# A change to a kernel

A Trainium2 kernel in raw Bass. Each change is traced through the code before it is run; then its result is given, and at the end why.

## The inputs

From the reference program:

~~~python
D_MODEL = 1024
BATCH = 1
SEQ = 512
DEPTH = 1
N_HEADS = 8
HEAD_DIM = 64
ATTN_WIDTH = N_HEADS * HEAD_DIM
KV_RANK = 128
IDX_HEADS = 8
IDX_DIM = 64
TOPK_MAX = 256
Q_BLOCK = 128
CHUNK = 128
GMLP_GROUPS = 4
GMLP_GROUP_DIM = 128
GMLP_WIDTH = GMLP_GROUPS * GMLP_GROUP_DIM
NUM_BUCKETS = 32
MAX_DISTANCE = 128
N_GROUPS = 4
EXPERTS_PER_GROUP = 8
N_EXPERTS = N_GROUPS * EXPERTS_PER_GROUP
TOP_K_INNER = 2
D_FF_EXPERT = 256
EPS = 1e-6
IN_SIZES = (ATTN_WIDTH, KV_RANK, IDX_HEADS * IDX_DIM, IDX_DIM, IDX_HEADS, GMLP_WIDTH, GMLP_WIDTH, D_MODEL, D_MODEL)
IN_COLS = ATTN_WIDTH + KV_RANK + IDX_HEADS * IDX_DIM + IDX_DIM + IDX_HEADS + 2 * GMLP_WIDTH + 2 * D_MODEL
DEPTH_2 = 2
N_HEADS_2 = 16
ATTN_WIDTH_2 = N_HEADS_2 * HEAD_DIM
DILATED_PATTERNS = ((128, 1), (512, 4), (2048, 16))
N_GROUPS_2 = len(DILATED_PATTERNS)
FOX_Q_BLOCK = 128
ROT_DIM = HEAD_DIM // 4
ROPE_THETA = 500000.0
D_FF = -(-8 * D_MODEL // (3 * 256)) * 256
RMS_EPS = 1e-6
NEG_INF = -1e30
def setup_inputs(seed=0):
    out = dict(first_inputs(seed))
    for name, value in second_inputs(seed + 1).items():
        if name != "x":
            out[name + "_2"] = value
    return out
def setup_inputs(seed=0):
    import zlib
    import numpy as np
    out = dict(_drawn_inputs(seed))
    spreads = {}
    factors = {'kv_norm_g': 4.367,
     'ln_v_g': 8.0,
     'ln_v_b': 5.228,
     'b_spatial': 8.0,
     'norm1_g': 3.17,
     'router_expert_b': 2.69,
     'final_norm_g': 4.301,
     'a_norm_2': 8.0,
     'b_norm_2': 6.675,
     'final_norm_2': 7.146,
     'ffn_norm_2': 5.805}
    for name, (base, spread) in spreads.items():
        noise = np.random.default_rng([zlib.crc32(name.encode()), seed]).standard_normal(out[name].shape)
        drawn = base * np.exp(spread * noise) if base else spread * noise
        out[name] = __import__('jax').numpy.asarray(drawn.astype(out[name].dtype))
    for name, factor in factors.items():
        out[name] = (out[name] * factor).astype(out[name].dtype)
    return out
~~~

## The kernel

This version passes the check below. Parts that the changes do not touch are left out, as marked.

~~~python
import concourse.bass as bass
from concourse import mybir
from contextlib import ExitStack
F32 = mybir.dt.float32
F32R = mybir.dt.float32r
I32 = mybir.dt.int32
ALU = mybir.AluOpType
ACT = mybir.ActivationFunctionType
AXX = mybir.AxisListType.X
P = 128
T = 512
NT = T // P
D = 1024
KD = D // P
HALF = 512
HH = 8
DH = 64
NE = 32
NG = 4
EPG = NE // NG
FE = 256
# ... lines 22 to 26 left out
SCALE = DH ** -0.5
# ... lines 28 to 47 left out
B_PROJ = 17
B_WOUT = 21
B_DIL = 25
B_AOUT = 61
B_FFN = [65, 115]
B_FOX = 99
B_BOUT = 111
N_BLOCKS = 149
# ... lines 56 to 61 stand in the diff
    def at(name, kb, shape, dt=F32):
        return nc.alloc_sbuf_tensor_at(name, shape, dt, offset=int((kb + 16) * 1024))
    X = at("X", 1, [P, NT, D])
# ... lines 65 to 76 left out
    causal_r = small("causal_r", [P, P], F32R)
# ... lines 78 to 93 left out
    rsum = small("rsum", [P, 32])
    rinv = small("rinv", [P, 32])
# ... lines 96 to 105 left out
    h_high = at("h_high", 77, [P, KD, T], F32R)
    h_low = at("h_low", 93, [P, KD, T], F32R)
    AR = 109
    xn = at("xn", AR + 80, [P, NT, D])
# ... lines 110 to 112 left out
    PT = at("PT", AR + 94, [P, 2, T])
# ... lines 114 to 130 left out
    sc = at("sc", AR + 88, [P, 3, T])
# ... lines 132 to 177 left out
    qk = at("qk", AR, [P, 8, HALF])
    dqT = at("dqT", AR + 16, [P, 4, T])
    dkT = at("dkT", AR + 24, [P, 4, T])
    o_st = at("o_st", AR + 32, [P, NT, HALF])
    dV = at("dV", AR + 64, [P, 2, NT, HALF])
    rot = at("rot", AR + 40, [P, 4, 8, 8, 8])
    dsc = at("dsc", AR + 48, [P, 3, T])
    dPT = at("dPT", AR + 54, [P, 3, T])
    og = at("og", AR, [P, NT, 2, D])
    act_high = at("act_high", AR, [P, 8, T], F32R)
# ... lines 188 to 202 stand in the diff
    fz = at("fz", AR + 93.75, [P, NT, 16])
    fm = at("fm", AR + 94, [P, NT, 16])
    fe = at("fe", AR + 94.25, [P, NT, 16])
    c_tok = at("c_tok", AR + 94.5, [P, NT, 16])
    cT = at("cT", AR + 94.75, [16, T])
    d_band = nc.dram_tensor("d_band", [HH, P * BAND], F32, kind="Internal").ap()
    d_rows = nc.dram_tensor("d_rows", [2 * T, D], F32, kind="Internal").ap()
    d_y = nc.dram_tensor("d_y", [2 * T, D], F32, kind="Internal").ap()
    d_o = nc.dram_tensor("d_o", [2, T, D], F32, kind="Internal").ap()
    d_c = nc.dram_tensor("d_c", [16, T], F32, kind="Internal").ap()
    d_lse = nc.dram_tensor("d_lse", [3, T, 16], F32, kind="Internal").ap()
    bank = [ctx.enter_context(nc.psum_tensor(f"bank{i}", [P, 512], F32)) for i in range(8)]
    G = bank[0:4]
# ... lines 216 to 234 left out
    block_used = sem("block_used")
# ... lines 236 to 270 left out
    at_scores = sem("at_scores")
    at_read = sem("at_read")
    at_max = sem("at_max")
    at_prob = sem("at_prob")
    at_turned = sem("at_turned")
    at_copied = sem("at_copied")
    at_out = sem("at_out")
    at_done = sem("at_done")
# ... lines 279 to 363 left out
    fo_row = sem("fo_row")
    fo_row_stored = sem("fo_row_stored")
    fo_ncb = sem("fo_ncb")
    masks_made = sem("masks_made")
    ix_masked = sem("ix_masked")
    fo_out = sem("fo_out")
    fo_evac = sem("fo_evac")
    bo_out = sem("bo_out")
    bo_free = sem("bo_free")
# ... lines 373 to 381 left out
        return t[:, slot, :].rearrange("p (k n) -> p k n", k=k)
    TWO_NORMS = [(0, 0), (0, 1), (1, 0), (0, 2), (1, 1), (0, 3), (1, 2), (1, 3)]
    def first_head(q, heads):
# ... lines 385 to 393 stand in the diff
        return t[:, chunk, tile:T:NT]
    @block.sync
    def _(sp):
# ... lines 397 to 403 left out
        def load_wide(n, w, k0, col):
            dst = shaped(raw, n % 2, 4)
            load(n, n % 2, [(dst[:, 2 * i:2 * i + 2, :],
                             by_k(w)[:, k0 + 2 * i:k0 + 2 * i + 2, col:col + 512]) for i in range(2)])
        def load_tall(n, w, col):
            dst = shaped(raw, n % 2, 8)
            load(n, n % 2, [(dst[:, 4 * i:4 * i + 4, :],
                             by_k(w)[:, 4 * i:4 * i + 4, col:col + 256]) for i in range(2)])
        w_in = a["w_in"][0]
        for t in range(NT):
            sp.dma_start(X[:, t, :], a["x"][0, t * P:(t + 1) * P, :]).then_inc(tile_loaded[t], 16)
        sp.dma_start(cst[:, :], a["table"]).then_inc(cst_loaded, 16)
        sp.dma_start(ws_raw[:, :, :], a["w_spatial"][0].rearrange("g i j -> i g j")).then_inc(ws_loaded, 16)
        dst = shaped(raw, 0, 8)
# ... lines 418 to 420 left out
        for dst, src in ((onehot[:, :], a["buckets"]), (relb[:, :], a["rel_bias"])):
            sp.dma_start(dst, src).then_inc(band_vec_loaded, 16)
        for dst, src in ((lng[:, :], a["ln_v_g"]), (lnb[:, :], a["ln_v_b"])):
            sp.dma_start(dst, src.partition_broadcast(P)).then_inc(ln_loaded, 16)
# ... lines 425 to 436 left out
        sp.dma_start(bs_b[:, :, :].rearrange("p g i -> p (g i)"),
                     a["b_spatial"][0].rearrange("g i -> (g i)").partition_broadcast(P)).then_inc(bs_loaded, 16)
# ... lines 439 to 457 left out
        for half in range(2):
# ... lines 459 to 550 left out
        def ffn_loads(l):
            w_gu, w_dn = by_k(a["ffn_w_gu_2"][l]), a["ffn_w_down_2"][l]
            for r, chunks in enumerate(FF_ROUNDS):
# ... lines 554 to 561 left out
                for half in range(2):
                    for i in range(2):
                        n = n0 + chunks + 2 * half + i
                        k0, kn = FF_CHUNK[r] + 4 * i, min(4, chunks - 4 * i)
                        dst = shaped(raw, n % 2, 4)
                        src = by_k(w_dn)
                        load(n, n % 2, [(dst[:, k:k + kn // 2, :],
                                         src[:, k0 + k:k0 + k + kn // 2, 512 * half:512 * half + 512])
# ... lines 570 to 600 stand in the diff
            sp.wait_ge(nm_rows, 7 * NT + t + 1)
            sp.dma_start(a["out"][0, t * P:(t + 1) * P, :], xn[:, t, :]).then_inc(out_stored, 16)
        sp.wait_ge(out_stored, 16 * NT)
    @block.tensor
    def _(pe):
        def phase_mark():
            pe.drain().then_inc(phase_done, 1)
        def phase_end(k):
            phase_mark()
            pe.wait_ge(phase_done, 3 * k)
        def pass3(out, sta, mov, start, stop):
            pe.matmul(out, sta[0], mov[0], start=start, stop=False)
            pe.matmul(out, sta[0], mov[1], start=False, stop=False)
            return pe.matmul(out, sta[1], mov[0], start=False, stop=stop)
# ... lines 615 to 624 left out
        def weights(slot, k):
            return shaped(w_high, slot, k), shaped(w_low, slot, k)
        def block_ready(n):
            pe.wait_ge(low_done, n + 1)
# ... lines 629 to 637 left out
        def turn_norm(r, product):
            pe.wait_ge(nm_rows, NT * (r + 1))
            first = chunk[0]
            for c in range(KD + 2):
                if c >= 2:
                    pe.wait_ge(turn_free, first + c - 1)
# ... lines 644 to 646 left out
        def by_rows(n, mov_k, act, k0, kn, outs, free, done, start, stop, order=0):
            block_ready(n)
            wh, wl = weights(n % 2, mov_k)
# ... lines 650 to 662 left out
        hh = (h_high, h_low)
# ... lines 664 to 668 left out
        def tall(n, j0, before=None):
            block_ready(n)
            wh, wl = weights(n % 2, 8)
# ... lines 672 to 682 left out
        wh, wl = weights(0, 8)
# ... lines 684 to 707 left out
        for kh in range(2):
# ... lines 709 to 713 left out
        for qt in range(1, NT):
            for h in range(HH):
# ... lines 716 to 718 left out
                pe.matmul(SB[unit % 2][:, 0:(qt + 1) * P], qiT[rows, h // 2, qt * P:(qt + 1) * P],
                          kiT[rows, 0:(qt + 1) * P], start=True, stop=True).then_inc(ix_scores, 1)
# ... lines 721 to 723 left out
        with pe.Fori(0, 2) as it:
            for c in range(2):
                n = B_GATES + c
                pe.wait_ge(low_done, 2 * it + n + 1)
                wh, wl = weights(n % 2, 8)
                for m in range(2):
                    j = 20 + 2 * c + m
                    pe.wait_ge(in_evac, 4 * it + j - 7)
                    for k in range(KD):
                        cc = slice(m * P, (m + 1) * P)
# ... lines 734 to 748 left out
                                 start=True, stop=True)
            last.then_inc(gm_out, 1)
        for t in range(NT):
# ... lines 752 to 762 stand in the diff
                pe.matmul(S3[u % deep][:, 0:(qt + 1) * P], q_[rows, h // 2, qt * P:(qt + 1) * P],
                          k_[rows, h // 2, 0:(qt + 1) * P], start=True, stop=False)
                cols, adds = mask(qt, h)
                pe.matmul(S3[u % deep][:, cols], ident_r[:, :], adds, start=False, stop=True).then_inc(at_scores, 1)
            def turn_probs(u):
# ... lines 768 to 786 stand in the diff
                if u + deep < units:
                    scores(u + deep)
                if u >= 1:
                    times_values(u - 1)
# ... lines 791 to 800 stand in the diff
        def late_gate(i, k):
            j, n = 28 + i, B_GATES + 4 + i // 2
            if k == 0 and i % 2 == 0:
                block_ready(n)
            if k == 0 and i >= 2:
                pe.wait_ge(in_evac, j - 5)
            wh, wl = weights(n % 2, 8)
            cc = slice((i % 2) * P, (i % 2 + 1) * P)
            last = pass3(G[2 + i % 2][:, :], (wh[:, k, cc], wl[:, k, cc]),
                         (h_high[:, k, :], h_low[:, k, :]), k == 0, k == KD - 1)
            if k == KD - 1:
                last.then_inc(in_out, 1)
        def picked(qt, h):
            if h == 0:
                pe.wait_ge(ix_masked, qt + 1)
# ... lines 816 to 818 left out
        pe.wait_ge(at_done, NT)
        pe.wait_ge(at_copied, 32)
# ... lines 821 to 825 left out
        for b in range(4):
            block_ready(B_PROJ + b)
            wh, wl = weights((B_PROJ + b) % 2, 4)
            src0 = 0 if b % 2 == 0 else 4
            for m in range(4):
                if b:
                    pe.wait_ge(pj_free, 4 * (b - 1) + m + 1)
                for k in range(4):
                    cc = slice(m * P, (m + 1) * P)
# ... lines 835 to 838 left out
        def rows_out(n0, act, out, free, before=None):
# ... lines 840 to 1038 left out
        def swiglu(l):
            for r, chunks in enumerate(FF_ROUNDS):
# ... lines 1041 to 1045 left out
                def first_block(k):
# ... lines 1047 to 1050 left out
                    wh, wl = weights(n0 % 2, 8)
                    for m in range(2):
                        cc = slice(m * P, (m + 1) * P)
# ... lines 1054 to 1057 left out
                def up(i, peeled):
                    for c in range(1 if peeled else 0, 2):
                        pe.wait_ge(low_done, n0 + c + 1 + 2 * i)
                        wh, wl = weights((n0 + c) % 2, 8)
                        if not peeled or f0:
                            pe.wait_ge(ff_mul, f0 + c - 1 + 2 * i)
                        for m in range(2):
                            cc = slice(m * P, (m + 1) * P)
# ... lines 1066 to 1078 left out
                for half in range(2):
                    outs = bank[4:8] if half == 0 else bank[0:4]
                    for i in range(2):
                        n = n0 + chunks + 2 * half + i
                        kn = min(4, chunks - 4 * i)
                        if half == 0:
                            pe.wait_ge(ff_low, f0 + 4 * i + kn)
# ... lines 1086 to 1088 left out
        def first_fox(k):
            if k == 0:
                block_ready(B_FOX)
            wh, wl = weights(B_FOX % 2, 8)
            for m in range(2):
                cc = slice(m * P, (m + 1) * P)
                last = pass3(G[2 + m][:, :], (wh[:, k, cc], wl[:, k, cc]), (h_high[:, k, :], h_low[:, k, :]),
                             k == 0, k == KD - 1)
                if k == KD - 1:
                    last.then_inc(fo_out, 1)
        turn_norm(5, first_fox)
        pe.wait_ge(fo_lowd, 1)
        for t in range(NT):
# ... lines 1102 to 1176 stand in the diff
    @block.scalar
    def _(act):
        def phase_mark():
            act.drain().then_inc(phase_done, 1)
        def phase_end(k):
            phase_mark()
            act.wait_ge(phase_done, 3 * k)
        def split_high(n, slot, uses):
            act.wait_ge(raw_loaded[slot], 32 * uses)
            act.activation(w_high[:, slot, :], raw[:, slot, :], ACT.Copy).then_inc(high_done, 1)
        def ahead(n):
            if n + 2 < N_BLOCKS:
                split_high(n + 2, n % 2, (n + 2) // 2 + 1)
        halves = [0]
        def half_read():
            halves[0] += 1
            act.wait_ge(block_used, halves[0])
        def norm_tile(q, t, ready, count):
            act.wait_ge(ready, count)
            act.activation(xn[:, t, :], X[:, t, :], ACT.Square, accum_out=ss[:, t:t + 1]).then_inc(nm_squares, 1)
            act.wait_ge(nm_mean, q + 1)
            act.activation(rms[:, t:t + 1], msq[:, t:t + 1], ACT.Sqrt).then_inc(nm_root, 1)
        chunk = [0]
        def turned_high(dst, scale=None):
            m = chunk[0]
            chunk[0] += 1
            act.wait_ge(turned, m + 1)
            kw = {} if scale is None else {"scale": scale}
            act.activation(dst, TB[m % 2][:, :], ACT.Copy, **kw).then_inc(turn_high, 1)
# ... lines 1206 to 1210 left out
        for dst, v in vecs:
# ... lines 1212 to 1246 left out
        for qt in range(1, NT):
# ... lines 1248 to 1270 left out
        for m in range(4):
            act.wait_ge(kv_out, m + 1)
            act.activation(KT[:, m, :], G[m][:, :], ACT.Copy).then_inc(kv_copied, 1)
        phase_end(1)
# ... lines 1275 to 1306 stand in the diff
        for m in range(4):
            turned_high(h_high[:, m, :])
        phase_end(2)
        for b in range(4):
            act.wait_ge(pj_out, 4 * (b + 1))
            ahead(B_PROJ + b)
            if b % 2:
                for m in range(4):
                    c = 4 * (b // 2) + m
                    act.wait_ge(pj_sum, c + 1)
                    act.activation(merged_high[:, c, :], gates[:, c, :], ACT.Copy).then_inc(pj_high, 1)
# ... lines 1318 to 1334 left out
        act.activation(rt_split[:, :, 0:36], rt_raw[:, :, :], ACT.Copy).then_inc(rt_high_done, 1)
# ... lines 1336 to 1344 left out
        def up_part(ring, b, q):
            act.activation(up_high[:, b, :, FE * q:FE * q + FE], ring[:, q, :].rearrange("p (k n) -> p k n", k=KD),
                           ACT.Copy).then_inc(m_high, 1)
# ... lines 1348 to 1401 left out
        def empty_group(v, i):
            kind, t = divmod(i, NT)
# ... lines 1404 to 1417 left out
        for v in range(6):
# ... lines 1419 to 1423 left out
            units = NT * per_tile
            def copy(u):
                act.wait_ge(at_turned, unit0 + u + 1)
                act.activation(dPT[:, u % 3, :], TB[u % 2][:, :], ACT.Copy).then_inc(at_copied, 1)
# ... lines 1428 to 1451 left out
            act.wait_ge(at_prob, unit0 + units)
            if v:
                act.wait_ge(dl_lse_stored, 16 * v)
            act.activation(lse[:, :, :], rsum[:, :].rearrange("p (t h) -> p t h", h=HH), ACT.Ln).then_inc(dl_ln, 1)
# ... lines 1456 to 1463 left out
        def swiglu(l):
            for r, chunks in enumerate(FF_ROUNDS):
                n0 = B_FFN[l] + FF_BLOCK[r]
                f0 = 22 * l + FF_CHUNK[r]
                with act.Fori(0, chunks // 2) as i:
                    for c in range(2):
# ... lines 1470 to 1474 left out
                        act.activation(act_high[:, bass.ds(c + 2 * i, 1), :],
                                       gu[:, c, :].rearrange("p (o n) -> p o n", o=1), ACT.Copy).then_inc(ff_high, 1)
                for half in range(2):
                    n = n0 + chunks + 2 * half
                    half_read()
                    ahead(n)
                    if r == 2 and half:
                        for t in range(NT):
                            norm_tile(NT * (5 + 2 * l) + t, t, ff_down_free, (3 * l + r) * 8 + 4 + t + 1)
                    act.wait_ge(ff_down_out, (3 * l + r) * 8 + 4 * (half + 1))
                    ahead(n + 1)
        turned_norm(3)
        swiglu(0)
        phase_end(11)
# ... lines 1489 to 1538 stand in the diff
        phase_end(14)
    @block.vector
    def _(dve):
        def phase_mark():
            dve.drain().then_inc(phase_done, 1)
        def phase_end(k):
            phase_mark()
            dve.wait_ge(phase_done, 3 * k)
        steps = [0]
        def step(ins):
            steps[0] += 1
            ins.then_inc(dve_step, 1)
            dve.wait_ge(dve_step, steps[0])
        def mul(out, x, y):
            return dve.tensor_tensor(out=out, in0=x, in1=y, op=ALU.mult)
        def add(out, x, y):
            return dve.tensor_tensor(out=out, in0=x, in1=y, op=ALU.add)
# ... lines 1556 to 1559 left out
        def turned_low(dst, high, scale=None):
            m = chunk[0]
            chunk[0] += 1
            highs[0] += 1
            dve.wait_ge(turn_high, highs[0])
            if scale is None:
                last = sub(dst, TB[m % 2][:, :], high.bitcast(F32))
            else:
                last = dve.scalar_tensor_tensor(out=dst, in0=TB[m % 2][:, :], scalar=scale,
                                                in1=high.bitcast(F32), op0=ALU.mult, op1=ALU.subtract)
            last.then_inc(turn_free, 1)
# ... lines 1571 to 1575 left out
        def norm_tile(q, t, dst, wide=None, turned=False):
            dve.wait_ge(nm_squares, q + 1)
            dve.tensor_scalar(msq[:, t:t + 1], ss[:, t:t + 1], 1.0 / D, EPS, ALU.mult, ALU.add).then_inc(nm_mean, 1)
            dve.wait_ge(nm_root, q + 1)
            step(dve.reciprocal(rstd[:, t:t + 1], rms[:, t:t + 1]))
            if wide is None:
                last = dve.tensor_scalar(dst[:, t, :], X[:, t, :], rstd[:, t:t + 1], None, ALU.mult)
            elif turned:
                last = dve.scalar_tensor_tensor(out=dst[:, t, :].rearrange("p (k q) -> p q k", k=KD),
                                                in0=X[:, t, :].rearrange("p (q k) -> p q k", k=KD),
                                                scalar=rstd[:, t:t + 1],
                                                in1=wide[:, :].rearrange("p (q k) -> p q k", k=KD),
                                                op0=ALU.mult, op1=ALU.mult)
            else:
                last = dve.scalar_tensor_tensor(out=dst[:, t, :], in0=X[:, t, :], scalar=rstd[:, t:t + 1],
                                                in1=wide[:, :], op0=ALU.mult, op1=ALU.mult)
            last.then_inc(nm_rows, 1)
# ... lines 1593 to 1641 left out
        for qt in range(1, NT):
# ... lines 1643 to 1657 left out
        for qt in range(1, NT):
# ... lines 1659 to 1672 left out
        dve.tensor_scalar(msq[:, :], ss[:, :], 1.0 / HALF, EPS, ALU.mult, ALU.add).then_inc(ln_var, 1)
# ... lines 1674 to 1681 left out
        phase_end(1)
        dve.wait_ge(bs_loaded, 16)
        for g in range(4):
            dve.wait_ge(gm_out, g + 1)
            add(sc[:, 0, :].rearrange("p (c i) -> p c i", c=NT), G[g][:, :].rearrange("p (c i) -> p c i", c=NT),
# ... lines 1687 to 1702 stand in the diff
                    dve.wait_ge(at_turned, base + u - 2)
                dve.tensor_tensor_reduce(sc_[:, u % 3, 0:k], S3[u % deep][:, 0:k], bias(t, h, k), 1.0, -TAKEN,
# ... lines 1705 to 1715 stand in the diff
        step(dve.tensor_copy(h_high[:, 4:8, :], uT[:, :, :]))
        sub(h_low[:, 4:8, :], uT[:, :, :], h_high[:, 4:8, :].bitcast(F32)).then_inc(g_done, 1)
        for m in range(4):
            turned_low(h_low[:, m, :], h_high[:, m, :])
        phase_end(2)
        for b in range(4):
            for m in range(4):
# ... lines 1723 to 1725 left out
                mul(g, G[m][:, :], g).then_inc(pj_free, 1)
# ... lines 1727 to 1732 left out
        def onto_x(out, free, r, wide=None):
            for half in range(2):
                for t in range(NT):
                    dve.wait_ge(out, 4 * half + t + 1)
# ... lines 1737 to 1766 left out
        groups = logit[:, :, 0:NG]
# ... lines 1768 to 1777 left out
        step(dve.scalar_tensor_tensor(out=el2[:, :, :], in0=oh[:, 0, :, :], scalar=NEG, in1=el[:, :, :],
                                      op0=ALU.mult, op1=ALU.add))
# ... lines 1780 to 1813 left out
        ends, starts = scan[:, cur, :], scan[:, 1 - cur, :]
        step(sub(starts, ends, ntile[:, :]))
        slots = cst[:, C_SLOT:C_SLOT + NE]
        step(dve.scalar_tensor_tensor(out=starts, in0=starts, scalar=float(NE - 1), in1=slots,
                                      op0=ALU.add, op1=ALU.subtract))
        over, cut, own = rv[:, 0:2, :], rv[:, 3:5, :], rv[:, 6:8, :]
# ... lines 1820 to 1831 left out
        step(dve.scalar_tensor_tensor(out=row_of[:, :, :], in0=cut, scalar=float(-R), in1=posf[:, :, :],
                                      op0=ALU.mult, op1=ALU.add))
# ... lines 1834 to 1844 left out
        step(dve.tensor_tensor(out=slotf[:, :, :], in0=ends[0:1, :].unsqueeze(1).broadcast_to([1, SLOTS - NE, NE]),
                               in1=cst[0:1, C_SLOT:C_SLOT + SLOTS - NE].unsqueeze(2).broadcast_to([1, SLOTS - NE, NE]),
                               op=ALU.is_le))
# ... lines 1848 to 2001 left out
        step(dve.tensor_tensor(out=lmax[:, :, :], in0=lse3[:, 0], in1=lse3[:, 1], op=ALU.max))
        step(dve.tensor_tensor(out=lmax[:, :, :], in0=lmax[:, :, :], in1=lse3[:, 2], op=ALU.max))
# ... lines 2004 to 2028 left out
        def swiglu(l):
            for r, chunks in enumerate(FF_ROUNDS):
                f0 = 22 * l + FF_CHUNK[r]
                with dve.Fori(0, chunks // 2) as i:
                    for c in range(2):
                        f = f0 + c + 2 * i
                        dve.wait_ge(ff_silu, f + 1)
                        mul(gu[:, c, :], silu[:, c, :], G[2 * c + 1][:, :]).then_inc(ff_mul, 1)
# ... lines 2037 to 2039 left out
                for half in range(2):
                    outs = bank[4:8] if half == 0 else bank[0:4]
                    for t in range(NT):
                        dve.wait_ge(ff_down_out, (3 * l + r) * 8 + 4 * half + t + 1)
# ... lines 2044 to 2057 left out
        step(add(fz[:, :, :], z[:, :, 0:16], fb[:, :].unsqueeze(1).broadcast_to([P, NT, 16])))
# ... lines 2059 to 2061 left out
        dve.wait_ge(fo_l, 1)
        dve.scalar_tensor_tensor(out=fz[:, :, :], in0=fz[:, :, :], scalar=0.0, in1=fe[:, :, :],
                                 op0=ALU.min, op1=ALU.subtract).then_inc(fo_f, 1)
        dve.wait_ge(fo_c, 1)
# ... lines 2066 to 2094 stand in the diff
        phase_end(14)
    @block.gpsimd
    def _(pool):
# ... lines 2098 to 2127 left out
        def step(j, b):
            pool.wait_ge(m_turned, j + 1)
            gather(j + 2, b, 2 * j + 1)
            pool.wait_ge(m_y, j - 1)
            scatter(j - 3, 1 - b, 2 * j + 2)
# ... lines 2133 to 2150 left out
        for v in range(6):
            hf, g = divmod(v, 3)
# ... lines 2153 to 2158 left out
            heads = slice(HH * hf, HH * hf + HH)
# ... lines 2160 to 2222 left out
~~~

## The check

Each version is built for the chip and then run in the instruction-level simulator with its race detector on. The run must end, and the outputs must be finite and agree with the reference within bounds. A version can fail by a data race, a semaphore race, a deadlock, NaN or inf, wrong values, a read of memory that it has not written, or a refusal by the build. The simulator fills memory that was never written with NaN and refuses most reads of bytes that still belong to an earlier tile. The race detector takes semaphore waits and drains, with what follows from them, as order. Queue order serves between TensorE's matmuls and transposes, except in the row-tile case below; on another engine it does not order a compute instruction's write after an earlier compute instruction's read, whatever the distance. It also counts as data races, when nothing orders them, two engines on one PSUM bank and 32-partition quadrant, reads included; two matmuls from different row tiles of one tiling mode into one bank and quadrant; and two Pool instructions in which different Q7 cores both read or both write the same 16 partitions, the cores being counted from each operand's start partition. A wait on an engine's compute instruction covers its earlier compute instructions. Most reads of SBUF or PSUM bytes last written under another tensor's name are refused, padding included.

## Change 1, to the kernel above

~~~diff
--- before.py
+++ after.py
@@ -56,6 +56,7 @@
 FF_ROUNDS = [8, 8, 6]
 FF_CHUNK = [0, 8, 16]
 FF_BLOCK = [0, 12, 24]
+QUAD = 4
 NORM_IN, NORM_MOE, NORM_A, NORM_F0, NORM_B, NORM_F1 = range(6)
 def two_blocks_kernel(nc, a):
     ctx = ExitStack()
@@ -188,15 +189,15 @@
     act_low = at("act_low", AR + 16, [P, 8, T], F32R)
     silu = at("silu", AR + 32, [P, 2, T])
     gu = at("gu", AR + 36, [P, 2, T])
-    fqT = [at("fqT0", AR, [P, 4, T]), at("fqT1", AR + 40, [P, 4, T])]
-    fkT = [at("fkT0", AR + 8, [P, 4, T]), at("fkT1", AR + 48, [P, 4, T])]
-    fV = [at("fV0", AR + 16, [P, NT, HALF]), at("fV1", AR + 56, [P, NT, HALF])]
-    ncb = at("ncb", AR + 24, [P, HH, T])
-    ncb1 = [at("ncb1a", AR + 64, [P, 4, T]), at("ncb1b", AR, [P, 4, T])]
-    o_high, o_low = h_high, h_low
-    fo_tok = at("fo_tok", AR + 72, [P, NT, HALF])
-    fsc = at("fsc", AR + 80, [P, 3, T])
-    fPT = at("fPT", AR + 86, [P, 2, T])
+    fqT = [at("fqT0", AR, [P, 2, T]), at("fqT1", AR + 12, [P, 2, T])]
+    fkT = [at("fkT0", AR + 4, [P, 2, T]), at("fkT1", AR + 16, [P, 2, T])]
+    fV = [at("fV0", AR + 8, [P, NT, QUAD * DH]), at("fV1", AR + 20, [P, NT, QUAD * DH])]
+    ncb = [at("ncb0", AR + 24, [P, QUAD, T]), at("ncb1", AR + 32, [P, QUAD, T])]
+    o_high = at("o_high", AR + 40, [P, KD, T], F32R)
+    o_low = at("o_low", AR + 56, [P, KD, T], F32R)
+    fo_tok = at("fo_tok", AR + 72, [P, NT, QUAD * DH])
+    fsc = at("fsc", AR + 76, [P, 3, T])
+    fPT = at("fPT", AR + 82, [P, 2, T])
     fw_raw = at("fw_raw", AR + 24, [P, KD, 16])
     fw_split = at("fw_split", AR + 24.5, [P, KD, 32], F32R)
     fb = at("fb", AR + 25.5, [P, 16])
@@ -385,9 +386,20 @@
         return q if heads == 4 else 4 * (q // 2) + q % 2
     def units_after(v):
         return [1, 1, 1, 2, 1, 1, 1, 2, 1, 1, 1, 3] if v % 3 == 0 else [1, 0, 0, 2, 0, 0, 1, 2, 0, 0, 0, 2]
-    GATE_STEPS, FOX_STEPS, OUT_STEPS = 2, 3, 1
-    def groups_after(steps, each, groups, units=32):
-        return [[i for i in range(groups) if (each * (i + 1) - 1) // steps == u] for u in range(units)]
+    GATE_STEPS = [2] * 32
+    FOX_STEPS = [4] * 8 + [3] * 8
+    OUT_STEPS = [3] * 8 + [2] * 8
+    GATE_ENDS = [KD * (i + 1) for i in range(8)]
+    FOX_ENDS = [KD * (i + 1) for i in range(8)]
+    OUT_ENDS = [4 * (i + 1) for i in range(8)] + [32 + 2 * (i + 1) for i in range(8)]
+    def groups_after(steps, ends):
+        done = [sum(steps[:u + 1]) for u in range(len(steps))] + [max(ends)]
+        return [[i for i, e in enumerate(ends) if (done[u - 1] if u else 0) < e <= done[u]] for u in range(len(done))]
+    OUT_LAST = [(0, 0), (1, 0), (0, 1), (1, 1), (0, 2), (0, 3), (1, 2), (1, 3)]
+    def out_group(g):
+        if g < 16:
+            return (g // 4 % 2, g % 4, 0, 4) if g < 8 else (g // 4 % 2, g % 4, 4, 2)
+        return OUT_LAST[g - 16] + (6, 2)
     def tokens(t, chunk, tile, order):
         if order == 0:
             return t[:, chunk, tile * P:(tile + 1) * P]
@@ -570,31 +582,32 @@
                                         for k in (0, kn // 2)])
         ffn_loads(0)
         w_b = a["b_w_in_2"][0]
-        for i in range(2):
-            load_tall(B_FOX + i, w_b, 256 * i)
+        def fox_load(r, kind):
+            load_tall(B_FOX + 3 * r + kind, w_b, kind * D + 256 * r)
+        def decay_rows(r):
+            sp.dma_start(ncb[r % 2][:, :, :], d_c[QUAD * r:QUAD * r + QUAD, :].partition_broadcast(P)).then_inc(fo_ncb, 16)
+            sp.wait_ge(fo_ncb, 16 * (r + 1))
+        fox_load(0, 0)
+        fox_load(0, 1)
         sp.wait_ge(phase_done, 3 * 11)
         sp.dma_start(fw_raw[:, :, :], by_k(w_b)[:, :, 3 * D:3 * D + 16]).then_inc(fo_loaded, 16)
         sp.dma_start(fb[:, :], a["b_f_2"][0].partition_broadcast(P)).then_inc(fo_loaded, 16)
-        for hf in range(2):
-            for kind in range(0 if hf else 1, 2):
-                for i in range(2):
-                    load_tall(B_FOX + 6 * hf + 2 * kind + i, w_b, kind * D + hf * HALF + 256 * i)
-            if hf == 0:
-                sp.wait_ge(fo_row, 1)
-                sp.dma_start(d_c, cT[:, :]).then_inc(fo_row_stored, 16)
-                sp.wait_ge(fo_row_stored, 16)
-                sp.dma_start(ncb[:, :, :], d_c[0:HH, :].partition_broadcast(P)).then_inc(fo_ncb, 16)
-                sp.wait_ge(fo_ncb, 16)
-                sp.dma_start(ncb1[0][:, :, :], d_c[HH:HH + 4, :].partition_broadcast(P)).then_inc(fo_ncb, 16)
-            for i in range(2):
-                load_wide(B_FOX + 6 * hf + 4 + i, w_b, 4 * i, 2 * D + hf * HALF)
+        fox_load(0, 2)
+        sp.wait_ge(fo_row, 1)
+        sp.dma_start(d_c, cT[:, :]).then_inc(fo_row_stored, 16)
+        sp.wait_ge(fo_row_stored, 16)
+        decay_rows(0)
+        decay_rows(1)
+        for r in range(1, 4):
+            fox_load(r, 0)
+            if r > 1:
+                sp.wait_ge(at_max, 96 + 16 * (r - 1))
+                decay_rows(r)
+            fox_load(r, 1)
+            fox_load(r, 2)
         for kh in range(2):
             for half in range(2):
                 load_wide(B_BOUT + 2 * kh + half, a["b_w_out_2"][0], 4 * kh, 512 * half)
-            if kh == 0:
-                sp.wait_ge(at_scores, 96 + 32)
-                sp.wait_ge(fo_ncb, 32)
-                sp.dma_start(ncb1[1][:, :, :], d_c[HH + 4:2 * HH, :].partition_broadcast(P)).then_inc(fo_ncb, 16)
         ffn_loads(1)
         sp.dma_start(gw2[:, :], a["final_norm_2"].partition_broadcast(P)).then_inc(gw2_loaded, 16)
         for t in range(NT):
@@ -752,11 +765,11 @@
             pe.wait_ge(gm_free, t + 1)
             pe.matmul(G[t][:, :], ckvT[:, t * P:(t + 1) * P], w_uv[:, :], start=True, stop=True)\
               .then_inc(kv_out, 1)
-        def attend(base, tile0, q_, k_, v_, sc_, pt_, mask, steps, each):
+        def attend(base, tile0, q_, k_, v_, sc_, pt_, mask, steps, each, heads=HH):
             deep = 2
-            units = NT * HH
+            units = NT * heads
             def scores(u):
-                qt, h = divmod(u, HH)
+                qt, h = divmod(u, heads)
                 if u >= deep:
                     pe.wait_ge(at_max, base + u - deep + 1)
                 rows = slice(DH * (h % 2), DH * (h % 2) + DH)
@@ -768,19 +781,19 @@
                 pe.wait_ge(at_prob, base + u + 1)
                 if u >= deep:
                     pe.wait_ge(at_copied, base + u - deep + 1)
-                for kt in range(u // HH + 1):
+                for kt in range(u // heads + 1):
                     last = pe.transpose(T3[u % deep][:, kt * P:(kt + 1) * P],
                                         sc_[:, u % 3, kt * P:(kt + 1) * P], ident)
                 last.then_inc(at_turned, 1)
             def times_values(u):
-                qt, h = divmod(u, HH)
+                qt, h = divmod(u, heads)
                 pe.wait_ge(at_copied, base + u + 1)
                 if h == 0 and qt >= 2:
                     pe.wait_ge(at_done, tile0 + qt - 1)
                 for kt in range(qt + 1):
                     last = pe.matmul(G[qt % 2][:, h * DH:(h + 1) * DH], pt_[:, u % deep, kt * P:(kt + 1) * P],
                                      v_[:, kt, h * DH:(h + 1) * DH], start=(kt == 0), stop=(kt == qt))
-                if h == HH - 1:
+                if h == heads - 1:
                     last.then_inc(at_out, 1)
             def unit(u):
                 turn_probs(u)
@@ -791,10 +804,12 @@
             for u in range(deep):
                 scores(u)
             for u in range(units):
-                for step in steps[each * u:each * u + each]:
+                first = sum(each[:u])
+                for step in steps[first:first + each[u]]:
                     step()
                 unit(u)
             times_values(units - 1)
+            return steps[sum(each):]
         pe.wait_ge(kv_copied, 8)
         pe.wait_ge(turn_free, chunk[0])
         pe.wait_ge(masks_made, 1)
@@ -1102,75 +1117,77 @@
             for k in range(KD):
                 last = narrow(SB[0][:, t * 32:(t + 1) * 32], [tokens(x, k, t, 0) for x in hh], fw_split, 16, k)
         last.then_inc(fo_logit, 1)
+        def project_fox(r, i, k):
+            kind, m = (i // 2, i % 2) if i < 4 else (2, i - 4)
+            j, n = 8 * r + i, B_FOX + 3 * r + kind
+            if k == 0 and j >= 2:
+                pe.wait_ge(fo_evac, j - 1)
+            if k == 0 and m == 0:
+                block_ready(n)
+            wh, wl = weights(n % 2, 8)
+            if kind < 2:
+                cc = slice(m * P, (m + 1) * P)
+                last = pass3(G[2 + j % 2][:, :], (wh[:, k, cc], wl[:, k, cc]),
+                             (h_high[:, k, :], h_low[:, k, :]), k == 0, k == KD - 1)
+            else:
+                last = pass3(G[2 + j % 2][:, 0:QUAD * DH], [tokens(x, k, m, 0) for x in hh],
+                             (wh[:, k, :], wl[:, k, :]), k == 0, k == KD - 1)
+            if k == KD - 1:
+                last.then_inc(fo_out, 1)
+        def out_fox(g, i):
+            half, t, k0, kn = out_group(g)
+            n = B_BOUT + 2 * (k0 // 4) + half
+            if i == 0:
+                block_ready(n)
+                if g >= 2:
+                    pe.wait_ge(bo_free, g - 1)
+            wh, wl = weights(n % 2, 4)
+            last = pass3(G[2 + g % 2][:, :], [tokens(x, k0 + i, t, 0) for x in (o_high, o_low)],
+                         (wh[:, (k0 + i) % 4, :], wl[:, (k0 + i) % 4, :]), i == 0, i == kn - 1)
+            if i == kn - 1:
+                last.then_inc(bo_out, 1)
+        def diagonal(qt, h):
+            return slice(qt * P, (qt + 1) * P), causal_r[:, :]
+        for k in range(KD):
+            project_fox(0, 2, k)
         pe.wait_ge(fo_f, 1)
         for t in range(NT):
             for q in range(t + 1):
                 last = pe.matmul(SB[1][:, t * 16:(t + 1) * 16], ones if q < t else cst[:, C_TRI:C_TRI + P],
                                  fz[:, q, :], start=(q == 0), stop=(q == t))
         last.then_inc(fo_c, 1)
+        for k in range(KD):
+            project_fox(0, 3, k)
         pe.wait_ge(fo_ct, 1)
         for t in range(NT):
             last = pe.transpose(SB[0][0:16, t * P:(t + 1) * P], c_tok[:, t, :], ident)
         last.then_inc(fo_sel, 1)
-        def project_fox(hf, i, k):
-            kind, m = divmod(i, 4)
-            j, n = 12 * hf + i, B_FOX + 6 * hf + 2 * kind
-            out = G[2 + j % 2]
-            if k == 0 and j >= 2:
-                pe.wait_ge(fo_evac, j - 1)
-            if kind < 2:
-                if k == 0 and m % 2 == 0:
-                    block_ready(n + m // 2)
-                wh, wl = weights((n + m // 2) % 2, 8)
-                cc = slice((m % 2) * P, (m % 2 + 1) * P)
-                last = pass3(out[:, :], (wh[:, k, cc], wl[:, k, cc]),
-                             (h_high[:, k, :], h_low[:, k, :]), k == 0, k == KD - 1)
-            else:
-                kh = k // 4
-                if k % 4 == 0 and m == 0:
-                    block_ready(n + kh)
-                wh, wl = weights((n + kh) % 2, 4)
-                last = pass3(out[:, :], [tokens(x, k, m, 0) for x in hh],
-                             (wh[:, k % 4, :], wl[:, k % 4, :]), k == 0, k == KD - 1)
-                if k == 3 and m == NT - 1:
-                    last.then_inc(block_used, 1)
-            if k == KD - 1:
-                last.then_inc(fo_out, 1)
-        def out_fox(i, k):
-            b, t = divmod(i, NT)
-            n, kh = B_BOUT + b, b // 2
-            if k == 0 and t == 0:
-                block_ready(n)
-            if k == 0 and i >= 2:
-                pe.wait_ge(bo_free, i - 1)
-            wh, wl = weights(n % 2, 4)
-            last = pass3(G[2 + i % 2][:, :], [tokens(x, 4 * kh + k, t, 0) for x in (o_high, o_low)],
-                         (wh[:, k, :], wl[:, k, :]), k == 0, k == 3)
-            if k == 3:
-                last.then_inc(bo_out, 1)
-        def diagonal(qt, h):
-            return slice(qt * P, (qt + 1) * P), causal_r[:, :]
-        for i in range(2, 12):
+        for i in range(4, 8):
             for k in range(KD):
                 project_fox(0, i, k)
-        for hf in range(2):
-            pe.wait_ge(fo_evac, 12 * (hf + 1))
+        pe.wait_ge(fo_row, 1)
+        for r in range(4):
+            pe.wait_ge(fo_evac, 8 * (r + 1))
             pe.wait_ge(turn_free, chunk[0])
-            if hf:
-                attend(96 + 32, 28 + NT, fqT[1], fkT[1], fV[1], fsc, fPT, diagonal,
-                       [lambda i=i, k=k: out_fox(i, k) for i in range(8) for k in range(4)], OUT_STEPS)
+            if r < 3:
+                steps = [lambda i=i, k=k: project_fox(r + 1, i, k) for i in range(8) for k in range(KD)]
             else:
-                attend(96, 28, fqT[0], fkT[0], fV[0], fsc, fPT, diagonal,
-                       [lambda i=i, k=k: project_fox(1, i, k) for i in range(12) for k in range(KD)], FOX_STEPS)
-            pe.wait_ge(at_done, 28 + NT * (hf + 1))
-            pe.wait_ge(at_copied, 96 + 32 * (hf + 1))
-            for m in range(4):
+                steps = [lambda g=g, i=i: out_fox(g, i) for g in range(16) for i in range(out_group(g)[3])]
+            rest = attend(96 + 16 * r, 28 + NT * r, fqT[r % 2], fkT[r % 2], fV[r % 2], fsc, fPT, diagonal,
+                          steps, FOX_STEPS if r < 3 else OUT_STEPS, QUAD)
+            for step in rest[:len(rest) // 2] if r == 3 else rest:
+                step()
+            pe.wait_ge(at_done, 28 + NT * (r + 1))
+            pe.wait_ge(at_copied, 96 + 16 * (r + 1))
+            for m in range(2):
                 turn([fo_tok[:, t, m * P:(m + 1) * P] for t in range(NT)])
+        for step in rest[len(rest) // 2:]:
+            step()
         pe.wait_ge(turn_free, chunk[0])
-        phase_end(12)
-        for i in range(8, 16):
-            for k in range(4):
-                out_fox(i, k)
+        for g in range(16, 24):
+            for i in range(2):
+                out_fox(g, i)
+        phase_mark()
         phase_end(13)
         swiglu(1)
         phase_end(14)
@@ -1275,32 +1292,35 @@
         for t in range(NT):
             act.wait_ge(kv_out, 5 + t)
             act.activation(V[:, t, :], G[t][:, :], ACT.Copy).then_inc(kv_copied, 1)
-        def attend(base, sc_, pt_, groups, empty, blocks):
+        def attend(base, sc_, pt_, groups, empty, blocks, heads=HH):
             deep = 2
             def copy(u):
-                k = (u // HH + 1) * P
+                k = (u // heads + 1) * P
                 act.wait_ge(at_turned, base + u + 1)
                 act.activation(pt_[:, u % deep, 0:k], T3[u % deep][:, 0:k], ACT.Copy).then_inc(at_copied, 1)
             def unit(u):
-                k = (u // HH + 1) * P
+                k = (u // heads + 1) * P
                 act.wait_ge(at_max, base + u + 1)
                 act.activation(sc_[:, u % 3, 0:k], sc_[:, u % 3, 0:k], ACT.Exp, bias=nmx[:, u:u + 1], scale=-1.0,
                                accum_out=rsum[:, u:u + 1]).then_inc(at_prob, 1)
                 if u:
                     copy(u - 1)
-            for u in range(NT * HH):
+            for u in range(NT * heads):
                 unit(u)
                 for i in groups[u]:
                     empty(i)
                     blocks(i)
-            copy(NT * HH - 1)
+            copy(NT * heads - 1)
+            for i in groups[NT * heads]:
+                empty(i)
+                blocks(i)
         def take_gate(i):
             act.wait_ge(in_out, 28 + i + 1)
             act.activation(gates[:, 8 + i, :], G[2 + i % 2][:, :], ACT.Copy).then_inc(in_evac, 1)
         def gate_blocks(i):
             if i % 2:
                 ahead(B_GATES + 4 + i // 2)
-        attend(0, sc, PT, groups_after(GATE_STEPS, KD, 8), take_gate, gate_blocks)
+        attend(0, sc, PT, groups_after(GATE_STEPS, GATE_ENDS), take_gate, gate_blocks)
         act.wait_ge(in_evac, 32)
         for i in range(0, 8, 4):
             act.activation(gates[:, 8 + i:12 + i, :], gates[:, 8 + i:12 + i, :], ACT.Sigmoid)
@@ -1489,50 +1509,49 @@
         act.wait_ge(fo_loaded, 32)
         act.activation(fw_split[:, :, 0:16], fw_raw[:, :, :], ACT.Copy).then_inc(fo_high, 1)
         turned_norm(4)
+        def empty_fox(r, i):
+            kind, m = (i // 2, i % 2) if i < 4 else (2, i - 4)
+            j = 8 * r + i
+            act.wait_ge(fo_out, j + 1)
+            dst = [fqT, fkT, fV][kind][r % 2][:, m, :]
+            if kind == 0:
+                act.activation(dst, G[2 + j % 2][:, :], ACT.Copy, scale=-SCALE).then_inc(fo_evac, 1)
+            elif kind == 1:
+                act.activation(dst, G[2 + j % 2][:, :], ACT.Copy).then_inc(fo_evac, 1)
+            else:
+                act.activation(dst, G[2 + j % 2][:, 0:QUAD * DH], ACT.Copy).then_inc(fo_evac, 1)
+        def fox_blocks(r, i):
+            if i in (1, 3, 7):
+                ahead(B_FOX + 3 * r + min(i // 2, 2))
+        def out_ahead(g):
+            if g in (3, 7):
+                act.wait_ge(bo_out, g + 1)
+                ahead(B_BOUT + g // 4)
+        for i in range(2):
+            empty_fox(0, i)
+            fox_blocks(0, i)
         act.wait_ge(fo_e_in, 1)
         act.activation(fe[:, :, :], fm[:, :, :], ACT.Exp).then_inc(fo_e, 1)
         act.wait_ge(fo_e, 1)
         act.activation(fe[:, :, :], fe[:, :, :], ACT.Ln, bias=ones_col[:, :]).then_inc(fo_l, 1)
-        def empty_fox(hf, i):
-            kind, m = divmod(i, 4)
-            j, n = 12 * hf + i, B_FOX + 6 * hf + 2 * kind
-            if kind == 2 and m == NT - 1:
-                half_read()
-                ahead(n)
-            act.wait_ge(fo_out, j + 1)
-            dst = [fqT, fkT, fV][kind][hf][:, m, :]
-            if kind == 0:
-                act.activation(dst, G[2 + j % 2][:, :], ACT.Copy, scale=-SCALE).then_inc(fo_evac, 1)
-            else:
-                act.activation(dst, G[2 + j % 2][:, :], ACT.Copy).then_inc(fo_evac, 1)
-        def fox_blocks(hf, i):
-            kind, m = divmod(i, 4)
-            n = B_FOX + 6 * hf + 2 * kind
-            if kind < 2 and m == 1:
-                ahead(n)
-            if m == 3:
-                ahead(n + 1)
-        def out_ahead(i):
-            if i % NT == NT - 1:
-                act.wait_ge(bo_out, i + 1)
-                ahead(B_BOUT + i // NT)
-        for i in range(12):
+        for i in range(2, 8):
             empty_fox(0, i)
             fox_blocks(0, i)
-        for hf in range(2):
-            if hf:
-                attend(96 + 32, fsc, fPT, groups_after(OUT_STEPS, 4, 8), lambda i: None, out_ahead)
+        for r in range(4):
+            if r < 3:
+                attend(96 + 16 * r, fsc, fPT, groups_after(FOX_STEPS, FOX_ENDS), lambda i: empty_fox(r + 1, i),
+                       lambda i: fox_blocks(r + 1, i), QUAD)
             else:
-                attend(96, fsc, fPT, groups_after(FOX_STEPS, KD, 12), lambda i: empty_fox(1, i),
-                       lambda i: fox_blocks(1, i))
-            for m in range(4):
-                turned_high(o_high[:, 4 * hf + m, :])
-        phase_end(12)
-        for i in range(8, 15):
-            out_ahead(i)
-        for t in range(NT):
-            norm_tile(6 * NT + t, t, bo_free, 12 + t + 1)
-        out_ahead(15)
+                attend(96 + 16 * r, fsc, fPT, groups_after(OUT_STEPS, OUT_ENDS), lambda g: None, out_ahead, QUAD)
+            for m in range(2):
+                turned_high(o_high[:, 2 * r + m, :])
+        phase_mark()
+        act.wait_ge(bo_out, 16 + 6)
+        ahead(B_BOUT + 2)
+        for t in range(NT):
+            norm_tile(6 * NT + t, t, bo_free, 16 + OUT_LAST.index((1, t)) + 1)
+        act.wait_ge(bo_out, 24)
+        ahead(B_BOUT + 3)
         phase_end(13)
         turned_norm(5)
         swiglu(1)
@@ -1687,16 +1706,16 @@
                 bs_b[:, g, :].unsqueeze(1).broadcast_to([P, NT, P])).then_inc(gm_free, 1)
             dve.wait_ge(gm_free, g + 1)
             step(mul(uT[:, g, :], sc[:, 0, :], uT[:, g, :]))
-        def attend(base, tile0, sc_, bias, out, groups=None, between=None):
+        def attend(base, tile0, sc_, bias, out, groups=None, between=None, heads=HH):
             deep = 2
             def tile_end(t):
                 dve.wait_ge(at_out, tile0 + t + 1)
-                step(dve.reciprocal(rinv[:, HH * t:HH * t + HH], rsum[:, HH * t:HH * t + HH]))
-                mul(out[:, t, :].rearrange("p (h d) -> p h d", h=HH),
-                    G[t % 2][:, :].rearrange("p (h d) -> p h d", h=HH),
-                    rinv[:, HH * t:HH * t + HH].unsqueeze(2).broadcast_to([P, HH, DH])).then_inc(at_done, 1)
+                step(dve.reciprocal(rinv[:, heads * t:heads * t + heads], rsum[:, heads * t:heads * t + heads]))
+                mul(out[:, t, :].rearrange("p (h d) -> p h d", h=heads),
+                    G[t % 2][:, 0:heads * DH].rearrange("p (h d) -> p h d", h=heads),
+                    rinv[:, heads * t:heads * t + heads].unsqueeze(2).broadcast_to([P, heads, DH])).then_inc(at_done, 1)
             def unit(u):
-                t, h = divmod(u, HH)
+                t, h = divmod(u, heads)
                 k = (t + 1) * P
                 dve.wait_ge(at_scores, base + u + 1)
                 if u >= 3:
@@ -1705,11 +1724,13 @@
                                          ALU.add, ALU.min, nmx[:, u:u + 1]).then_inc(at_max, 1)
                 if h == 1 and t:
                     tile_end(t - 1)
-            for u in range(NT * HH):
+            for u in range(NT * heads):
                 unit(u)
                 for i in groups[u] if groups else ():
                     between(i)
             tile_end(NT - 1)
+            for i in groups[NT * heads] if groups else ():
+                between(i)
         dve.wait_ge(toep_loaded, 16 * HH)
         attend(0, 0, sc, lambda t, h, k: toep[:, h, T - k:T], o_tok)
         dve.wait_ge(in_out, 36)
@@ -2066,29 +2087,30 @@
         dve.tensor_copy(c_tok[:, :, :], SB[1][:, 0:64].rearrange("p (t h) -> p t h", h=16)).then_inc(fo_ct, 1)
         dve.wait_ge(fo_sel, 1)
         dve.tensor_copy(cT[:, :], SB[0][0:16, :]).then_inc(fo_row, 1)
-        def add_fox(i):
-            b, t = divmod(i, NT)
-            dve.wait_ge(bo_out, i + 1)
-            x = X[:, t, 512 * (b % 2):512 * (b % 2) + 512]
-            if i >= 8:
-                dve.wait_ge(bo_free, i - 7)
-            add(x, G[2 + i % 2][:, :], x).then_inc(bo_free, 1)
-        for hf in range(2):
-            def decay(t, h, k, hf=hf):
-                if t == 0 and h in (0, 4):
-                    dve.wait_ge(fo_ncb, 16 if hf == 0 else 32 if h == 0 else 48)
-                return (ncb[:, h, 0:k] if hf == 0 else ncb1[h // 4][:, h % 4, 0:k])
-            if hf:
-                attend(96 + 32, 28 + NT, fsc, decay, fo_tok, groups_after(OUT_STEPS, 4, 8), add_fox)
+        def add_fox(g):
+            half, t, _, _ = out_group(g)
+            dve.wait_ge(bo_out, g + 1)
+            x = X[:, t, 512 * half:512 * half + 512]
+            if g >= 8:
+                dve.wait_ge(bo_free, g - 7 if g < 16 else 8 + 4 * half + t + 1)
+            add(x, G[2 + g % 2][:, :], x).then_inc(bo_free, 1)
+        for r in range(4):
+            def decay(t, h, k):
+                if t == 0 and h == 0:
+                    dve.wait_ge(fo_ncb, 16 * (r + 1))
+                return ncb[r % 2][:, h, 0:k]
+            if r < 3:
+                attend(96 + 16 * r, 28 + NT * r, fsc, decay, fo_tok, None, None, QUAD)
             else:
-                attend(96, 28, fsc, decay, fo_tok)
-            for m in range(4):
-                turned_low(o_low[:, 4 * hf + m, :], o_high[:, 4 * hf + m, :])
-        phase_end(12)
-        for i in range(8, 16):
-            add_fox(i)
-            if i >= 12:
-                norm_tile(6 * NT + i - 12, i - 12, xn)
+                attend(96 + 16 * r, 28 + NT * r, fsc, decay, fo_tok, groups_after(OUT_STEPS, OUT_ENDS), add_fox, QUAD)
+            for m in range(2):
+                turned_low(o_low[:, 2 * r + m, :], o_high[:, 2 * r + m, :])
+        phase_mark()
+        for g in range(16, 24):
+            add_fox(g)
+            half, t, _, _ = out_group(g)
+            if half:
+                norm_tile(6 * NT + t, t, xn)
         phase_end(13)
         turned_norm(5)
         swiglu(1)
~~~

### Trace

1. The hunks in order.
- Constants: `QUAD = 4`.
- SBUF map from AR: `fqT`/`fkT`/`fV` become 4 KiB pairs over AR..AR+24. `ncb` is a pair at AR+24 and AR+32, `o_high`/`o_low` sit at AR+40/56, `fo_tok` at 72, `fsc` at 76, `fPT` at 82.
- Schedules: step lists, `groups_after(steps, ends)`, `OUT_LAST`, `out_group`.
- sync: `fox_load`, `decay_rows`, four rounds, semaphores `fo_ncb`, `at_max`.
- PE: `attend` with `heads` and leftover steps; `project_fox`/`out_fox` on G[2], G[3]; `rest`; `phase_mark`.
- ACT: `attend`, `empty_fox`, `fox_blocks`, `out_ahead`, the tail with `norm_tile`.
- DVE: `attend`, `add_fox`, rounds, the tail with `norm_tile`.

2. SBUF map. `fqT0` 0–4, `fkT0` 4–8, `fV0` 8–12, then the second set 12–24, `ncb` 24–40, `o_high` 40–56, `o_low` 56–72, `fo_tok` 72–76, `fsc` 76–82, `fPT` 82–86: disjoint among themselves. Is `ncb0` filled over `fw_raw`, `fw_split`, `fb` too early? `sp.wait_ge(fo_row, 1)` precedes it, and `fo_row` follows DVE's logits, which follow every read of those three. `xn` (80–96) overlaps `fsc` and `fPT`. Its transposes are drained through `turn_free` before the first `fsc` write. Closed.

3. Schedules. `GATE_STEPS`: done = 2, 4, ..., 64, so gate i lands at unit 4i+3, as the old formula (8(i+1)-1)//2 gives. `FOX_STEPS` sums to 32+24 = 56 of 64 steps, so the leftover is exactly group 7 (end 64), in `groups[16]`. `OUT_STEPS` sums to 24+16 = 40 of 32+16 = 48, so the leftover is ends 42..48, groups 12 to 15. PE's call for the gates is in left-out lines; it can pass the list by the same name.

4. Weight blocks. 99+3r+kind runs 99..110, then 111..114, then 115 = `B_FFN[1]`. `fox_blocks` frees kinds 0, 1, 2 at i = 1, 3, 7, each after `fo_out` of that kind's last group. The removed `block_used` increments (two on PE) go with the two removed `half_read()` calls on ACT, so the later count still agrees. `out_group`: g 0–3 use 111, 4–7 use 112, 8–11 use 113, 12–15 use 114, and from 16 on `6 // 4 = 1` gives 113/114 with rows 2, 3. The indices hold.

5. Can sync stall the loads? In round 0, ACT's `ahead(104)` needs block 106, which is loaded only after `sp.wait_ge(at_max, 112)`. It is requested in `groups[16]`, after round 0's last unit, and DVE reaches 112 without it. For r = 3 the gate is 128 and block 109 is wanted at round 1's end: the same. `ncb[0]` is overwritten only after all 16 reads by round 0's reduces. Closed by the `at_max` wait.

6. First projections. PE i = 2 needs `fo_evac` 1, i = 3 needs 2; ACT empties 0 and 1 before it waits on `fo_e_in`. ACT's `ahead(100)` wants block 102, loaded after `fo_row`; that comes from PE's transposes and DVE, neither needing ACT's later evacuations. The new `pe.wait_ge(fo_row, 1)` puts DVE's read of SB[0] before the attention. Closed.

7. Rounds. The first unit of round r+1 rewrites `nmx[:, 0]`; PE issues its scores after `at_copied` 96+16(r+1), so ACT's old Exps are complete. G[0]/G[1] are released by `at_done` 28+4(r+1). With heads = 4, unit 4t+1 calls `tile_end(t-1)`, whose `at_out` comes in PE unit 4t, needing only maxima already made. Middle trip: project group 5 ends at step 48, unit 13 (done 50); group 7 starts at step 56 and waits for group 5's evacuation, long done.

8. Round 3. Does g = 2, starting in unit 2, hang on `bo_free` 1? Group 0 ends at 4, unit 1 (done 6), so DVE adds it at unit 1. g = 8 in unit 12 needs `bo_free` 7: `add_fox(6)` at unit 9. Leftover: PE issues g 12 and 13, waits `at_done` 44 and `at_copied`, turns two chunks, then issues g 14 and 15. DVE's `tile_end(3)` precedes `add_fox(12)`, so g 14's `bo_free` 13 arrives. The body of `turn` is left out; both turn banks are free here by the round's opening `turn_free` wait together with the `at_copied` wait just before the turns. DVE then reaches `turned_low`, and PE's `turn_free` wait is met. Chunks 4, 5 are complete before round 3 starts. Closed.

9. The tail, by engine, with `bo_out` = 16 and `bo_free` = 16 at its start.
PE, g = 16..23: `if g >= 2: pe.wait_ge(bo_free, g - 1)`.
DVE: `add_fox(g)`, then `if half: norm_tile(6 * NT + t, t, xn)`, which begins with `dve.wait_ge(nm_squares, q + 1)`.
ACT: `act.wait_ge(bo_out, 16 + 6)`, `ahead(B_BOUT + 2)`, and only then the loop of `norm_tile`, which makes `nm_squares`.
`OUT_LAST` gives g 16 = (0,0), g 17 = (1,0), g 18 = (0,1), g 19 = (1,1), g 20 = (0,2), g 21 = (0,3).

10. Does DVE's first norm wait close a cycle with ACT's 22?
- DVE adds 16 and 17: `bo_free` = 18. g 17 has half 1, t 0, so DVE enters `norm_tile(24, 0)` and waits for `nm_squares` 25.
- The 25th square is ACT's first tail `norm_tile`, which stands behind `bo_out` 22.
- PE: g 18 needs `bo_free` 17, met; g 19 needs 18, met; g 20 needs 19, which is `add_fox(18)`, behind DVE's wait.
- So `bo_out` stops at 20. ACT wants 22, DVE wants ACT's square, PE wants DVE's add.
Nothing else printed raises `bo_out`, `bo_free` or, at this point, `nm_squares`; each engine's wait holds its own queue. The three wait on each other for ever, on every schedule.

11. Remaining places. `add_fox` for g >= 16 waits `8 + 4 * half + t + 1`, the previous add to the same X slice: correct. ACT's `bo_free` thresholds 18, 20, 23, 24 match the last half of each tile, and (0,t) precedes (1,t). ACT's squares into `xn` over `fsc`/`fPT` come after PE's `bo_out` 22, which covers PE's reads of those. `phase_mark()` plus `phase_end(13)` on three engines reach 39, so the phase count is sound.

12. Weighing: buffers, blocks, rounds and the interleaving close. The only fault found is certain: ACT's `bo_out` wait at 22 precedes the square that DVE needs after `add_fox(17)`, while PE with two banks cannot pass g 19 without DVE. The forecast is a deadlock in the output-projection tail.

Verdict before the run: it deadlocks (chance of passing: 3 in 100).

### Result

The version deadlocked.

~~~text
DeadlockException: Deadlock detected!
simulate(): machine quiescent with 21 timeline(s) still parked — deadlock:
  core 0 I-13091: parked on SemWait { wait: SyncWait { sync_type: semaphore, id: 247, ant_name: Some("bo_out"), wait_mode: sem_ge_imm, wait_value: Some(22), wait_reg: None }, receive_overhead_ns: 4 }
  core 0 I-15879: parked on SemWait { wait: SyncWait { sync_type: semaphore, id: 115, ant_name: Some("nm_squares"), wait_mode: sem_ge_imm, wait_value: Some(25), wait_reg: None }, receive_overhead_ns: 7 }
  core 0 I-16509: parked on SemWait { wait: SyncWait { sync_type: semaphore, id: 109, ant_name: Some("high_done"), wait_mode: sem_ge_reg, wait_value: None, wait_reg: Some("Pool_tmp_16506") }, receive_overhead_ns: 35 }
  core 0 I-16585: parked on SemWait { wait: SyncWait { sync_type: semaphore, id: 110, ant_name: Some("low_done"), wait_mode: sem_ge_reg, wait_value: None, wait_reg: Some("SP_tmp_933") }, receive_overhead_ns: 0 }
  core 0 I-9808: parked on SemWait { wait: SyncWait { sync_type: semaphore, id: 248, ant_name: Some("bo_free"), wait_mode: sem_ge_imm, wait_value: Some(19), wait_reg: None }, receive_overhead_ns: 29 }
[cut]
~~~

## Trying a fix

Step 10 found this. ACT is parked at `bo_out` 22, DVE at `nm_squares` 25, PE at `bo_free` 19. The tail needs the first two squares ahead of `act.wait_ge(bo_out, 16 + 6)`; block 113 is still in use until that count, so the wait must stay.

~~~diff
--- before.py
+++ after.py
@@ -1547,7 +1547,8 @@
                 turned_high(o_high[:, 2 * r + m, :])
         phase_mark()
-        act.wait_ge(bo_out, 16 + 6)
-        ahead(B_BOUT + 2)
-        for t in range(NT):
+        for t in range(NT):
+            if t == 2:
+                act.wait_ge(bo_out, 16 + 6)
+                ahead(B_BOUT + 2)
             norm_tile(6 * NT + t, t, bo_free, 16 + OUT_LAST.index((1, t)) + 1)
         act.wait_ge(bo_out, 24)
~~~

ACT squares tiles 0 and 1 at `bo_free` 18 and 20, so DVE passes both norms and PE reaches `bo_out` 22. Tiles 2 and 3 follow at 23 and 24. The earlier squares write `xn` over `fsc` and `fPT`, but `bo_free` 18 follows `bo_out` 18, after PE's last reads there. The remaining risk is a fault in left-out lines or after the tail, such as a wait on the dropped phase 12. It should pass. Chance of passing: 86 in 100.

The patched version passed the check.

The run confirms that the cycle is gone; the patched version was not run on a chip. The patch cures the fault and keeps the whole change. "needs the first two squares ahead" is too much: after the norm of tile 0, `add_fox(18)` and `add_fox(19)` bring `bo_free` to 20, enough for g = 21. By these counts `if t == 1` would also break the cycle (not run).

## Why change 1 failed

The deciding rule comes from the code: each engine's wait blocks what follows it in that engine's queue, so a wait for a group count must not stand before the work that the count depends on.

Before the change, ACT's last `bo_out` wait before its norms was for 12, and DVE's first norm came only with i = 12, so every add which that count needed was already clear of a norm.

A chip would hang as well (not run); the Trainium skill's page on debugging hangs lists unsatisfiable semaphore waits as a cause.

The trace in hindsight. Step 10 decided it, on the waits quoted in step 9. Step 3's remark on PE's gate call and step 8's use of `turn` rest on left-out lines. The failing run reached the tail, which settles that the four attention rounds do not hang; the pass of the patched version settles, for the checker, the buffers and counts closed in the other steps. Step 11's order for the squares, after `bo_out` 22, holds only in the failing version: in the patched version `bo_free` 18 and 20 precede the first two, and they too come after PE's reads of `fsc` and `fPT`.

To carry over. When output groups are reordered so that a norm starts between them, list each engine's waits in queue order around the first norm, and check that no engine, ahead of its own part of that norm, waits for a group count which the ring of two banks cannot reach until that norm is done.
